# A change to a kernel

A Trainium2 kernel in raw Bass. Each change is traced through the code before it is run; then its result is given, and at the end why.

## The inputs

From the reference program:

~~~python
D_MODEL = 2048
BATCH = 1
SEQ = 512
DEPTH = 1
D_MIX = D_MODEL
NSA_HEADS = 8
NSA_KV_HEADS = 2
NSA_GROUP = NSA_HEADS // NSA_KV_HEADS
NSA_HEAD_DIM = 128
NSA_WIDTH = NSA_HEADS * NSA_HEAD_DIM
NSA_KV_WIDTH = NSA_KV_HEADS * NSA_HEAD_DIM
CMP_BLOCK = 32
CMP_STRIDE = 16
SLC_BLOCK = 64
SLC_TOP_N = 16
WINDOW = 512
SLC_QBLK = 64
WIN_QBLK = 128
RWKV_WIDTH = D_MIX - NSA_WIDTH
RWKV_HEAD_DIM = 64
RWKV_HEADS = RWKV_WIDTH // RWKV_HEAD_DIM
DECAY_LORA = 64
AAA_LORA = 64
SHIFT_COLS = 3 * RWKV_WIDTH + DECAY_LORA + AAA_LORA
NUM_BUCKETS = 32
MAX_DISTANCE = 1024
NORM_EPS = 1e-6
RWKV_GN_EPS = 64e-5
COL_Q = NSA_WIDTH
COL_KV = 6 * NSA_KV_WIDTH
COL_GATE = 3 * NSA_HEADS
COL_ZA = NSA_WIDTH
COL_ZB = RWKV_WIDTH
IN_COLS = COL_Q + COL_KV + COL_GATE + COL_ZA + SHIFT_COLS + COL_ZB
DEPTH_2 = 2
CHUNK = 64
Q_BLOCK = 128
N_MIXERS = 2
EPS = 1e-6
A_HEADS = 16
A_NOPE = 128
A_ROPE = 64
A_QK = A_NOPE + A_ROPE
A_V = 128
A_Q_LORA = 512
A_KV_LORA = 512
A_WIDTH = A_HEADS * A_V
def setup_inputs(seed=0):
    out = dict(first_inputs(seed))
    for name, value in second_inputs(seed + 1).items():
        if name != "x":
            out[name + "_2"] = value
    return out
def setup_inputs(seed=0):
    import zlib
    import numpy as np
    out = dict(_drawn_inputs(seed))
    spreads = {}
    factors = {'cmp_pos_k': 8.0,
     'rwkv_ln_b': 3.672,
     'a_norm_2': 8.0,
     'a_q_norm_2': 8.0,
     'a_kv_norm_2': 8.0,
     'a_q_gain_2': 8.0,
     'a_k_gain_2': 8.0,
     'b_norm_2': 4.89,
     'b_q_gain_2': 8.0,
     'b_k_gain_2': 8.0,
     'b_lambda_q2_2': 36.07,
     'b_lambda_k2_2': 9.693,
     'b_subln_2': 178.058,
     'b_lambda_q1_2': 2.824,
     'b_lambda_k1_2': 5.071}
    for name, (base, spread) in spreads.items():
        noise = np.random.default_rng([zlib.crc32(name.encode()), seed]).standard_normal(out[name].shape)
        drawn = base * np.exp(spread * noise) if base else spread * noise
        out[name] = __import__('jax').numpy.asarray(drawn.astype(out[name].dtype))
    for name, factor in factors.items():
        out[name] = (out[name] * factor).astype(out[name].dtype)
    return out
~~~

## The kernel

This version passes the check below. Parts that the changes do not touch are left out, as marked.

~~~python
from contextlib import ExitStack, contextmanager
import numpy as np
import concourse.bass as bass
from concourse import mybir
F32 = mybir.dt.float32
F32R = mybir.dt.float32r
I32 = mybir.dt.int32
ALU = mybir.AluOpType
ACT = mybir.ActivationFunctionType
AX = mybir.AxisListType.X
P = 128
T = 512
# ... lines 13 to 444 left out
    def matmuls(self, pe, n, bank, xh, xl, k0, start, stop, part=None, parts=2):
# ... lines 446 to 483 left out
    def tokens(self, pe, n, bank, blocks, xh, xl, k0, start=True, stop=True):
# ... lines 485 to 561 left out
    Z, EV, S = room.tiles(2), room.tiles(2), room.tiles(3)
# ... lines 563 to 1011 left out
    def wait(self, eng, i, *steps):
        for s in steps if i >= 0 else ():
            e, name = s.split(".")
            eng.wait_ge(self.sem[e], i * self.n[e] + self.order[e][name])
# ... lines 1016 to 1059 left out
    N = Marks(k, "rwkvp",
              pe=["zw", "za", "ss", "rk", "tV", "tB", "tK", "tA", "bs"],
              act=["sgw", "sqk", "sga", "root", "rb", "ew", "ewi", "ewp", "am", "tokV", "tokB", "tokK", "tokA"],
              dve=["z0", "dr", "mr", "dk", "mk", "dv", "mv", "nmax", "nrec", "scan", "lp", "kn", "ba", "bt", "kp", "kt", "at", "rt", "bo", "wc", "bon"])
    G = Marks(k, "rwkvg", pe=["g0", "g1", "lm", "g2", "g3"], act=["gf0", "gf1"], dve=["gb0", "gb1", "t0a0", "t0a1", "gb2", "gb3", "tt0a", "t0b"])
    S = Marks(k, "rwkvs",
              pool=[f"lot{l}" for l in levels],
              pe=[f"{x}{h}{l}" for l in levels[:-1] for x in "xt" for h in halves] + ["uv"] + [f"{x}{h}{NL - 1}" for x in "xt" for h in halves] + ["pt0", "pt1", "gt", "h", "y", "q"] + [f"s{c}" for c in range(1, NCH - 1)] + ["yf"],
              act=[f"xc{h}{l}" for l in levels for h in halves] + ["uvc", "ptc0", "ptc1"],
              dve=[f"{x}{h}{l}" for l in levels[:-1] for h in halves for x in ("ta", "tb")] + [f"tb{h}{NL - 1}" for h in halves] + ["gti0", "gti1", "hb0", "hb1"] + [f"su{c}" for c in range(1, 4)] + ["qt0", "qt1"] + [f"su{c}" for c in range(4, NCH - 1)])
# ... lines 1070 to 2117 left out
def latent(k, st, units, res_out):
# ... lines 2119 to 2165 left out
    N = Marks(k, "mlap",
              pe=["k0", "k1", "kt0", "kt1", "rk0", "rk1", "qr", "qn0", "qn1", "qns"],
# ... lines 2168 to 2172 left out
    S = Marks(k, "mlas", pe=[f"s{u}" for u in steps], dve=[f"{x}{u}{e}" for u in steps for e in heads for x in "bm"], act=[f"x{u}{e}" for u in steps for e in heads])
# ... lines 2174 to 2206 left out
    with k.block() as block:
# ... lines 2208 to 2281 left out
        def _(pe):
            mm = nc.tensor.matmul
            ident = C("ident")
            def key(i, e):
                if i:
                    N.wait(pe, i - 1, f"dve.cq{1 - e}", f"act.sq{1 - e}")
# ... lines 2288 to 2316 left out
            def query(i, e):
# ... lines 2318 to 2321 left out
                N.did(st.features(pe, QNU[i], FB[1 - e][:, :], e * P, CH_, CL, 0), "pe", f"qn{e}")
# ... lines 2323 to 2325 left out
            def value(i, j):
                if i + 1 < NP:
                    N.wait(pe, i + 1, f"dve.ck{j}")
                else:
                    N.wait(pe, i, f"dve.cq{1 - j}", f"act.sq{1 - j}")
# ... lines 2331 to 2421 left out
                    last = nc.tensor.transpose(SB[x][:, blk(b)], RN[:, blk(b)], ident)
                last.then_inc(a_spread, 1)
            def rotary_key():
                pe.wait_ge(kp_q, 1)
                for tb in steps:
                    last = mm(MB[:, tb:tb + 1], SQ[:, 2, blk(tb)], C("cmask", 0, 1), start=True, stop=True)
                last.then_inc(kp_m, 1)
            after = {5: [lambda: latent_sums(0)], 9: [lambda: latent_sums(1)]}
            after.update({11: [rotary_key], 13: [lambda: key(0, 0), lambda: key(0, 1)], 14: [lambda: keys_turned(0, 1)],
                          15: [lambda: rotary(0), lambda: query(0, 0)],
                          16: [lambda: query(0, 1)], 17: [lambda: query_sums(0)],
                          AT - 1: [lambda: scores(0, 0)]})
            first_tiles()
            for t in range(2, AT):
                tile(t)
                for f in after.get(t, ()):
                    f()
            for i in range(NP):
                q = i + 1
                more = q < NP
                if more:
                    key(q, 0)
                else:
                    out_unit(0, 1)
                scores(i, 1)
                if more:
                    key(q, 1)
                    keys_turned(q, 0)
                turned(i, 0)
                if not more:
                    value(i, 0)
                scores(i, 2)
                if more:
                    keys_turned(q, 1)
                    value(i, 0)
                turned(i, 1)
                value(i, 1)
                scores(i, 3)
                if more:
                    for e in heads:
                        key_factors(q, e)
                else:
                    out_unit(1, 1)
                values(i, 0)
                if more:
                    rotary(q)
                turned(i, 2)
                if more:
                    query(q, 0)
                else:
                    out_unit(2, 1)
                turned(i, 3)
                if more:
                    query(q, 1)
                    values(i, 1)
                    query_sums(q)
                    scores(q, 0)
            out_unit(0, 0, 0)
            values(NP - 1, 1)
            for n in (1, 2):
                out_unit(n, 0, 0)
            for n in range(3):
                out_unit(n, 0, 1)
            for n in range(3, KT):
                out_unit(n, 1)
                out_unit(n, 0)
            S.wait(pe, NP - 1, "dve.b31")
            pe.wait_ge(o_lo, 8)
            st.matmuls(pe, OU[KT - 1, 0] + 1, SB[0], NHI, NLO, 0, True, False)
        @block.scalar
        def _(act):
            A = nc.scalar.activation
            def key_square(i, e):
                N.wait(act, i, f"pe.kt{e}")
                N.wait(act, i - 1, "pe.qns", "dve.meank")
                for tb in steps:
                    last = A(SQ[:, e, blk(tb)], MB[:, blk(tb)], ACT.Square, accum_out=KS[:, e * TB + tb:e * TB + tb + 1])
                N.did(last, "act", f"sk{e}")
            def rotary_square(i):
                N.wait(act, i, "dve.qg")
# ... lines 2502 to 2508 stand in the diff
                N.wait(act, i, f"dve.kg{e}")
                S.wait(act, i - 1, "pe.s3")
                N.did(A(KNH[e], KF[:, e, :], ACT.Copy), "act", f"kh{e}")
            def swapped(x, e):
                r = 64 * e
                A(SWS[r:r + 32, :], x[r + 32:r + 64, :], ACT.Copy, scale=-1.0)
                return A(SWS[r + 32:r + 64, :], x[r:r + 32, :], ACT.Copy)
            def rotary_swap(i):
                N.wait(act, i, "dve.qg")
                W.wait(act, i - 1, "dve.qa")
                swapped(QRF, 0)
                W.did(swapped(QRF, 1), "act", "sw")
            def rotary_key_swap():
                act.wait_ge(kp_s, 1)
                swapped(KPR, 0)
                swapped(KPR, 1).then_inc(kp_m, 1)
            def rotary_key_high(i):
                N.wait(act, i, "dve.kr1")
                S.wait(act, i - 1, "pe.s3")
                N.did(A(KRH, KRF, ACT.Copy), "act", "krh")
            def rotary_high(i):
                W.wait(act, i, "dve.qa")
                S.wait(act, i - 1, "pe.s3")
                W.did(A(QRH, QRF, ACT.Copy), "act", "qrh")
            def root(i, x):
                at = 0 if x == "k" else 2 * TB
                N.wait(act, i, "dve.mean" + x)
                r = RS[:, at:at + 2 * TB]
                N.did(A(r, RM[:, at:at + 2 * TB], ACT.Ln), "act", "ln" + x)
                N.wait(act, i, "act.ln" + x)
                N.did(A(r, r, ACT.Exp, scale=-0.5), "act", "root" + x)
            def value_copy(i, j):
                V_.wait(act, i, "pe." + "ab"[j])
                O.wait(act, i - 1, "pe.v1")
                V_.did(A(VT[:, 2 * j:2 * j + 2, :], FB[j][:, :].rearrange("p (b n) -> p b n", b=2), ACT.Copy), "act", "ab"[j])
            def exps(i, u):
                for e in heads:
                    j = 2 * (u % 2) + e
                    x = S_[:, u % 2, e, :]
                    S.wait(act, i, f"dve.m{u}{e}")
                    S.did(A(x, x, ACT.Exp, bias=MX[:, j:j + 1], accum_out=MX[:, 4 + j:5 + j]), "act", f"x{u}{e}")
            def copy(i, u):
                if u == 0:
                    O.wait(act, i - 1, "pe.v1")
                if u == 2:
                    O.wait(act, i, "pe.v0")
                for e in heads:
                    R.wait(act, i, f"pe.t{u}{e}")
                    R.did(A(PT[:, e, :, blk(u % 2)], TBK[e][:, :].rearrange("p (b t) -> p b t", t=P), ACT.Copy), "act", f"c{u}{e}")
            def high(i):
                O.wait(act, i, "dve.o1")
                if spilled(i):
                    if spilled(i - 1):
                        act.wait_ge(o_spill, 32 * (i - 4))
                    x = r32(HI)
                else:
                    if i >= 4:
                        V_.wait(act, NP - 1, "pe.b")
                    x = k.XH[:, slot(i):slot(i) + 2, :] if i < 4 else k.RESR[:, slot(i):slot(i) + 2, :]
                O.did(A(x, Z[i % 2], ACT.Copy), "act", "hi")
            def square(c):
                act.wait_ge(a_evac, c + 1)
                if c >= 3:
                    act.wait_ge(a_sum, c - 2)
                A(SQ[:, c % 3, :], RAW[:, c, :], ACT.Square).then_inc(a_sq, 1)
            def mean_root(x):
                act.wait_ge(a_mean, x + 1)
                A(RS[:, 0:TB], RS[:, 0:TB], ACT.Sqrt).then_inc(a_root, 1)
            def sigmoid(t):
                g = t - KPE_TILE - 1
                act.wait_ge(a_evac, t + 1)
                if g >= 2:
                    act.wait_ge(a_gate, g - 1)
                A(SG[g % 2], GT[:, g % 2, :], ACT.Sigmoid).then_inc(a_sig, 1)
            def split_ahead(x):
                for c in range(4 * x, 4 * x + 4):
                    act.wait_ge(a_norm, c + 1)
                    A(CH_[c], RAW[:, c, :], ACT.Copy).then_inc(a_hi, 1)
            def rotary_key_square():
                act.wait_ge(a_evac, KPE_TILE + 1)
# ... lines 2589 to 2644 left out
                exps(i, 2)
                if more:
                    root(q, "k")
                value_copy(i, 0)
                copy(i, 1)
                value_copy(i, 1)
                st.split_high(act, UT + 4 * i + 5)
                if not more:
                    high(i - 1)
                if more:
                    key_high(q, 0)
                    key_high(q, 1)
                    rotary_key_high(q)
                exps(i, 3)
                if more:
                    rotary_square(q)
                copy(i, 2)
                if more:
                    rotary_swap(q)
                    query_square(q, 0)
                st.split_high(act, UT + 4 * i + 6)
                copy(i, 3)
                if more:
                    rotary_high(q)
                    query_square(q, 1)
                if more:
                    root(q, "q")
            high(NP - 1)
            last = UT + 4 * NP + 3
            for n in range(KT):
                for u in range(last, OU[n, 0] + 4):
                    st.split_high(act, u)
                last = max(last, OU[n, 0] + 4)
                act.wait_ge(o_evac, n + 1)
                if n >= 2:
                    act.wait_ge(o_acc, n - 1)
                A(SQO[:, n % 2, :], RT[n % 6], ACT.Square).then_inc(o_sq, 1)
                A(NHI[n], RT[n % 6], ACT.Copy, scale=k.prm("b_norm", n)).then_inc(o_hi, 1)
        @block.gpsimd
        def _(pool):
            Pt = nc.gpsimd.tensor_tensor
            def squares_added(i):
                N.wait(pool, i, "act.sqr", "act.sq0", "act.sq1")
                N.did(Pt(SQ[:, 0, :], SQ[:, 0, :], SQ[:, 2, :], ALU.add), "pool", "sa0")
                N.wait(pool, i, "pool.sa0")
                N.did(Pt(SQ[:, 0, :], SQ[:, 0, :], SQ[:, 1, :], ALU.add), "pool", "sa1")
            for x in halves:
                pool.wait_ge(a_sq, 4 * x + 2)
                if x:
                    pool.wait_ge(a_spread, x)
                Pt(RN, SQ[:, 4 * x % 3, :], SQ[:, (4 * x + 1) % 3, :], ALU.add).then_inc(a_sum, 2)
                for c in (4 * x + 2, 4 * x + 3):
                    pool.wait_ge(a_sum, c)
                    pool.wait_ge(a_sq, c + 1)
                    Pt(RN, RN, SQ[:, c % 3, :], ALU.add).then_inc(a_sum, 1)
            for i in range(NP):
                for e in heads:
                    N.wait(pool, i, f"act.kh{e}")
                    S.wait(pool, i - 1, "pe.s3")
                    N.did(Pt(KNL[e], KF[:, e, :], f32(KNH[e]), ALU.subtract), "pool", f"kl{e}")
                N.wait(pool, i, "act.krh")
                N.did(Pt(KRL, KRF, f32(KRH), ALU.subtract), "pool", "krl")
                W.wait(pool, i, "act.qrh")
                W.did(Pt(QRL, QRF, f32(QRH), ALU.subtract), "pool", "qrl")
                squares_added(i)
            for n in range(KT):
                pool.wait_ge(o_sq, n + 1)
                if n == 0:
                    nc.gpsimd.tensor_copy(ACC, SQO[:, 0, :]).then_inc(o_acc, 1)
                else:
                    pool.wait_ge(o_acc, n)
                    nc.gpsimd.tensor_tensor(ACC, ACC, SQO[:, n % 2, :], ALU.add).then_inc(o_acc, 1)
        @block.vector
        def _(dve):
            V = nc.vector
            TTn, STT, TS = V.tensor_tensor, V.scalar_tensor_tensor, V.tensor_scalar
            def do(name, ins):
                N.did(ins, "dve", name)
            def key_copy(i, e):
                N.wait(dve, i, f"pe.k{e}")
                N.wait(dve, i - 1, f"pool.kl{e}")
                do(f"ck{e}", V.tensor_copy(KF[:, e, :], FB[e][:, :]))
            def query_copy(i, e):
                N.wait(dve, i, f"pe.qn{e}")
                S.wait(dve, i - 1, "pe.s3")
                do(f"cqh{e}", V.tensor_copy(QNH[e], FB[1 - e][:, :]))
                N.wait(dve, i, f"dve.cqh{e}")
                do(f"cq{e}", TTn(QNL[e], FB[1 - e][:, :], f32(QNH[e]), ALU.subtract))
            def key_means(i):
                N.wait(dve, i, "act.sk1")
                kpc = KPC.unsqueeze(1).broadcast_to([P, 2, TB])
                do("meank", STT(out=RM[:, 0:2 * TB].rearrange("p (e b) -> p e b", e=2), in0=KS.rearrange("p (e b) -> p e b", e=2), scalar=1.0 / QK, in1=kpc, op0=ALU.mult, op1=ALU.add))
            def key_diagonals(i):
                N.wait(dve, i, "act.rootk")
                for e in heads:
                    r = RS[:, e * TB:(e + 1) * TB].unsqueeze(2).broadcast_to([P, TB, P])
                    do(f"dg{e}", V.tensor_copy(SQ[:, e, :].rearrange("p (b t) -> p b t", t=P), r))
            def keys(i):
                N.wait(dve, i - 1, "pool.krl")
                for e in heads:
                    N.wait(dve, i, f"pe.rk{e}")
                    x = KF[:, e, :]
                    do(f"kg{e}", STT(out=x, in0=x, scalar=GK, in1=FB[e][:, :], op0=ALU.mult, op1=ALU.mult))
                    do(f"kr{e}", TTn(KRF[rows(e), :], KPR[rows(e), :], FB[e][rows(e), :], ALU.mult))
            def rotary_gain(i):
                N.wait(dve, i, "pe.qr")
                W.wait(dve, i - 1, "pool.qrl")
                do("qg", TS(QRF, FB[0][:, :], k.prm("q_gain", 1), None, ALU.mult))
            def rotary_turn(i):
                x = QRF
                W.wait(dve, i, "act.sw")
                W.did(TTn(SWS, SWS, SIN, ALU.mult), "dve", "sws")
                W.did(TTn(x, x, COS, ALU.mult), "dve", "qc")
                W.wait(dve, i, "dve.qc")
                W.did(TTn(x, x, SWS, ALU.add), "dve", "qa")
            def query_factors(i):
                N.wait(dve, i, "pe.qns")
                do("meanq", TS(RM[:, 2 * TB:4 * TB].rearrange("p (e b) -> p e b", e=2), MB[:, 2 * TB:4 * TB].rearrange("p (b e) -> p e b", e=2), 1.0 / QK, EPS, ALU.mult, ALU.add))
                N.wait(dve, i, "act.rootq")
                do("rq", TS(RQ[i % 2], RS[:, 2 * TB:4 * TB], QK ** -0.5, None, ALU.mult))
            def bias(i, u):
                S.wait(dve, i, f"pe.s{u}")
                N.wait(dve, i, "dve.rq")
                for e in heads:
                    j = 2 * (u % 2) + e
                    x = S_[:, u % 2, e, :]
                    if u < 2:
                        R.wait(dve, i - 1, f"pe.t{u + 2}{e}")
                    else:
                        R.wait(dve, i, f"pe.t{u - 2}{e}")
                    c = e * TB + u
                    S.did(STT(out=x, in0=SB[e][:, :], scalar=RQ[i % 2][:, c:c + 1], in1=DM[:, u, :], op0=ALU.mult, op1=ALU.add), "dve", f"b{u}{e}")
                    S.wait(dve, i, f"dve.b{u}{e}")
                    S.did(V.tensor_reduce(MX[:, j:j + 1], x, AX, ALU.max, negate=True), "dve", f"m{u}{e}")
            def scale(i, u):
                for e in heads:
                    j = 2 * (u % 2) + e
                    x = S_[:, u % 2, e, :]
                    S.wait(dve, i, f"act.x{u}{e}")
                    R.did(V.reciprocal(MX[:, 8 + j:9 + j], MX[:, 4 + j:5 + j]), "dve", f"r{u}{e}")
                    R.wait(dve, i, f"dve.r{u}{e}")
                    R.did(TS(x, x, MX[:, 8 + j:9 + j], None, ALU.mult), "dve", f"p{u}{e}")
            def output(i, j):
                O.wait(dve, i, f"pe.v{j}")
                if j == 0:
                    dve.wait_ge(z_in[i % 2], 16 * (i // 2) + 16)
                z = Z[i % 2][:, :, half(j)]
                O.did(TTn(z, OB[:, :].rearrange("p (e q) -> p e q", e=2), z, ALU.mult), "dve", f"o{j}")
            def low(i):
                O.wait(dve, i, "act.hi")
                x = slice(slot(i), slot(i) + 2)
                if spilled(i):
                    O.did(TTn(r32(Z[i % 2]), Z[i % 2], HI, ALU.subtract), "dve", "lo")
                elif i < 4:
                    O.did(TTn(k.XL[:, x, :], Z[i % 2], f32(k.XH[:, x, :]), ALU.subtract), "dve", "lo")
                else:
                    O.did(TTn(k.RESR[:, 8 + slot(i):10 + slot(i), :], Z[i % 2], f32(k.RESR[:, x, :]), ALU.subtract), "dve", "lo")
            def out_evac(n):
                st.used(dve, OU[n, 0])
                dve.wait_ge(rt_in[n % 6], 16 * (n // 6) + 16)
                TTn(RT[n % 6], OBK[n % 3][:, :], RT[n % 6], ALU.add).then_inc(o_evac, 1)
            def out_low(n):
                dve.wait_ge(o_hi, n + 1)
                STT(out=NLO[n], in0=RT[n % 6], scalar=k.prm("b_norm", n), in1=f32(NHI[n]), op0=ALU.mult, op1=ALU.subtract).then_inc(o_lo, 1)
            def evac(t):
                g = t - KPE_TILE - 1
                st.used(dve, AU[t, 1])
# ... lines 2812 to 3756 left out
~~~

## The check

Each version is built for the chip and then run in the instruction-level simulator with its race detector on. The run must end, and the outputs must be finite and agree with the reference within bounds. A version can fail by a data race, a semaphore race, a deadlock, NaN or inf, wrong values, a read of memory that it has not written, or a refusal by the build. The simulator fills memory that was never written with NaN and refuses most reads of bytes that still belong to an earlier tile. The race detector takes semaphore waits and drains, with what follows from them, as order. Queue order serves between TensorE's matmuls and transposes, except in the row-tile case below; on another engine it does not order a compute instruction's write after an earlier compute instruction's read, whatever the distance. It also counts as data races, when nothing orders them, two engines on one PSUM bank and 32-partition quadrant, reads included; two matmuls from different row tiles of one tiling mode into one bank and quadrant; and two Pool instructions in which different Q7 cores both read or both write the same 16 partitions, the cores being counted from each operand's start partition. A wait on an engine's compute instruction covers its earlier compute instructions. Most reads of SBUF or PSUM bytes last written under another tensor's name are refused, padding included.

## Change 1, to the kernel above

~~~diff
--- before.py
+++ after.py
@@ -2502,7 +2502,7 @@
                 N.wait(act, i - 1, "pool.sa1")
                 N.did(A(SQ[:, 2, :], FB[0][:, :], ACT.Square), "act", "sqr")
             def query_square(i, e):
-                N.wait(act, i, f"dve.cq{e}", "pe.rk0", "pe.rk1")
+                N.wait(act, i, f"pe.qn{e}", "pe.rk0", "pe.rk1")
                 A(SQ[rows(e), 0, :], FB[1 - e][rows(e), :], ACT.Square)
                 N.did(A(SQ[rows(e), 1, :], FB[1 - e][rows(1 - e), :], ACT.Square), "act", f"sq{e}")
             def key_high(i, e):
~~~

### Trace

1. The diff has one hunk, in `query_square(i, e)` on the scalar engine. The wait `f"dve.cq{e}"` becomes `f"pe.qn{e}"`; the waits on `pe.rk0` and `pe.rk1` stay. The buffers concerned are PSUM `FB[1 - e]` (read) and SBUF `SQ[:, 0, :]` and `SQ[:, 1, :]` (written). No shape, slot or increment changes.

2. Who writes `FB[1 - e]` before the read? `N.did(st.features(pe, QNU[i], FB[1 - e][:, :], e * P, CH_, CL, 0), "pe", f"qn{e}")` fills it. The new wait is on that mark, attached to the last matmul, so the data is complete. For e=0 the bank is FB[1]; for e=1 it is FB[0]. The read-after-write closes at `pe.qn{e}`.

3. Who else reads `FB[1 - e]` after `qn{e}`? On the vector engine, `query_copy(i, e)` has `N.wait(dve, i, f"pe.qn{e}")`, then `V.tensor_copy(QNH[e], FB[1 - e][:, :])` marked `cqh{e}`, then `TTn(QNL[e], FB[1 - e][:, :], f32(QNH[e]), ALU.subtract)` marked `cq{e}`. All 128 partitions of the bank are read twice.

4. Before the change, the scalar engine waited for `cq{e}`, so both vector reads had ended before either Square started. After it, both engines are released by the same mark `pe.qn{e}`. Is any other wait left that orders them? The waits on `pe.rk0` and `pe.rk1` concern matmuls of `key_factors`, issued before `query(q, e)` on the tensor queue: for i=0 their place is among the lines left out, but for q≥1 `key_factors(q, e)` precedes `query(q, 0)`. Neither mark comes after `cq{e}`.

5. Could the scalar queue carry the order through an earlier wait? Before `query_square(q, 0)` for q≥1 the printed sequence is `exps(i, 3)`, `rotary_square(q)`, `copy(i, 2)`, `rotary_swap(q)`. `exps(i, 3)` waits for `dve.m31`; `rotary_square` and `rotary_swap` wait for `dve.qg`; `rotary_swap` also waits for `dve.qa` of q-1. `dve.qg` needs `pe.qr`, issued before `query(q, 0)`, and its vector instruction reads FB[0]. These would cover `cq0` only if `query_copy(q, 0)` stood ahead of `qg` or `m31` on the vector queue. In the `dve` mark list (left out) the positions are not shown.

6. Can `query_copy(q, 0)` stand ahead of `qg`? `rotary(q)` writes `pe.qr` into FB[0], and `query(q, 0)` writes FB[1]. On the tensor queue `qn0` follows `qr` and `turned(i, 2)`. `turned(i, 2)` needs the scaled scores of u=2, unconnected with `cq0`. `qn0` comes after `qr`; the vector engine naturally handles `qg` first. FB[0] must be emptied by `qg` before `qn1`.

7. Now e=1. `query_square(q, 1)` follows `split_high`, `copy(i, 3)` and `rotary_high(q)`. `copy(i, 3)` waits for `pe.t3{e}`, which follows the vector's `p3{e}`. `rotary_high` waits for `dve.qa`. If `query_copy(q, 0)` precedes `p3` or `qa` on the vector queue, that covers `cq0` but too late for `query_square(q, 0)`. For `cq1`: `turned(i, 3)` is issued before `query(q, 1)`, so `pe.t3` cannot depend on `cq1`; `qa` could follow `cq1` only by its place among the vector calls left out.

8. Do the two engines meet in the same bank and quadrant? `A(SQ[rows(e), 0, :], FB[1 - e][rows(e), :], ...)` and the second Square together cover both 64-row halves of FB[1 - e], while the vector copy and subtract cover all four quadrants. The Trainium skill's page "PSUM — Partial Sum Buffer" states that ScalarE-read with VectorE-read of one bank and quadrant raises `PSUM_COLLISION`, and the check counts reads as well.

9. Later reuse of FB: `key(i, e)` waits for `dve.cq{1 - e}` and `act.sq{1 - e}`, and the last `value` likewise. Both readers are awaited separately, so overwriting is closed. `SQ` slots: the earlier users of `SQ[:, 0:2, :]` are the diagonals `dg{e}` read by `rk{e}`, still awaited. `squares_added` awaits `sq0` and `sq1`. No circular wait arises, since `qn{e}` is earlier than `cq{e}`.

10. Weighing: values stay right, and no deadlock appears. The remaining fault is that scalar and vector reads of FB[1 - e] have no printed order between them. The vector call order is left out and could only cover it by accident; for `query_square(q, 0)` the printed tensor order offers no later mark. A bank conflict is the forecast.

Verdict before the run: it fails with a data race (chance of passing: 7 in 100).

### Result

The version failed with a data race.

~~~text
PsumBankConflict: PSUM bank conflict (core 0): Activation READ(PS6) and the earlier DVE READ(PS6) both use PSUM bank 6, partitions 0-31, and nothing orders them: the earlier instruction is DVE instruction #1711 and engine Activation is only synchronized with DVE instructions through #1710.
Prior Instruction I-22461 : DVE TensorCopy wait:S[mlap_pe]>=8 out=[dt.float32r@EXTR_56_set+2048:[[3584, 128], [1, 512]]] in=[dt.float32@PS6_set:[[512, 128], [1, 512]]]  update:S[mlap_dve]++1
Current Instruction I-20941 : ACT Activation wait:S[mlap_pe]>=6 out=[dt.float32@AR_set+10240:[[17088, 64], [1, 512]]] in=[dt.float32@PS6_set:[[512, 64], [1, 512]], 0, 1, 0] func=ActivationFunctionType.Square 
~~~

## Trying a fix

Steps 4 and 8 found this. The ACT Square and DVE #1711, the first copy of `query_copy(0, 0)` (its pe>=8 is `qn0`), both read bank 6, `FB[1]`; ACT is ordered only through #1710. `query_copy` has to wait for `sq{e}`, which keeps the scalar engine's early start.

~~~diff
--- before.py
+++ after.py
@@ -2726,5 +2726,5 @@
                 do(f"ck{e}", V.tensor_copy(KF[:, e, :], FB[e][:, :]))
             def query_copy(i, e):
-                N.wait(dve, i, f"pe.qn{e}")
+                N.wait(dve, i, f"pe.qn{e}", f"act.sq{e}")
                 S.wait(dve, i - 1, "pe.s3")
                 do(f"cqh{e}", V.tensor_copy(QNH[e], FB[1 - e][:, :]))
~~~

`sq{e}` sits on the second Square, so both scalar reads end before either vector read starts, for both heads. No mark or count changes. The new risk is a circular wait: if the left-out vector order puts `query_copy(q, 1)` ahead of `qa`, or `query_copy(q, 0)` ahead of `m31` or `qg`, the engines block. The scalar order suggests the safe placement, so a pass is likelier. Chance of passing: 75 in 100.

The patched version passed the check.

The run confirms that the reversed wait orders the two readers and that no circular wait arises; on a chip the patched version was not run. The patch cures the fault. It gives up the vector copy's start at `pe.qn{e}`: `query_copy` now stands behind both Squares. It was already behind `rk0` and `rk1`, since these marks come before `qn{e}` in the printed `pe` list. The forecast's "safe placement" was a guess at the left-out vector calls, which the pass bears out.

## Why change 1 failed

The rule is in the check's statement: two engines on one PSUM bank and 32-partition quadrant count as a data race, reads included, unless something orders them. In the passing kernel the wait on `dve.cq{e}` put both vector reads before the Squares.

A chip would be harmed if the reads overlap: the Trainium skill's page "PSUM — Partial Sum Buffer" records ScalarE-read with VectorE-read raising `PSUM_COLLISION`, mostly with wrong data. This kernel on a chip: not run.

The trace in hindsight. The forecast was right. Steps 3, 4 and 8 decided it, and their findings on the two readers hold. Step 4 is wrong to leave the place of `rk0` and `rk1` open for i=0: the calls of `key_factors(0, e)` are left out, but the printed `pe` mark list puts both marks before `qr` and `qn0`, so they cannot follow `cq0`. Steps 5 to 7 worked through q≥1, while the reported pair is i=0, e=0. Step 6's "naturally handles `qg` first" is a guess, since the vector call order is not printed; step 2's mark on the last matmul rests on the left-out body of `st.features`. The result settles the doubt in steps 5 and 10 for that pair: no other wait carried the order. For e=1 and later trips the failing run shows nothing. The patched version passed as a whole, with the wait in place for both heads and all trips.

To carry over. When a wait on another engine's reader is replaced by a wait on the common producer, list every reader of that PSUM bank: a ScalarE and a VectorE read of one bank and quadrant still need an order between them, in either direction, from semaphore waits and drains or what follows from them.
